# A change to a kernel

A Trainium2 kernel in raw Bass. Each change is traced through the code before it is run; then its result is given, and at the end why.

## The inputs

From the reference program:

~~~python
D_MODEL = 1024
BATCH = 1
SEQ = 256
DEPTH = 1
MEM_LEN = 256
HEAD_DIM = 64
LRU_WIDTH = D_MODEL // 2
LRU_BLOCKS = 8
LRU_BLOCK_W = LRU_WIDTH // LRU_BLOCKS
CONV_W = 4
LRU_C = 8.0
MOBA_HEADS = 4
MOBA_WIDTH = MOBA_HEADS * HEAD_DIM
MOBA_BLOCK = 256
MOBA_TOPK = 3
Q_CHUNK = 128
MEM_HEADS = 4
MEM_WIDTH = MEM_HEADS * HEAD_DIM
MIX_WIDTH = LRU_WIDTH + MOBA_WIDTH + MEM_WIDTH
IN_WIDTH = 2 * LRU_WIDTH + 3 * MOBA_WIDTH + MEM_WIDTH
D_FF = ((8 * D_MODEL // 3 + 127) // 128) * 128
NORM_EPS = 1e-6
DEPTH_2 = 2
CHUNK = 64
Q_BLOCK = 128
EPS = 1e-6
MAX_OFFSET = 4096
HG_HEADS = 4
HG_DK = 128
HG_DV = 128
HG_WIDTH = HG_HEADS * HG_DV
MLA_HEADS = 8
MLA_NOPE = 64
MLA_ROPE = 32
MLA_V = 64
MLA_Q_LORA = 384
MLA_KV_LORA = 256
MLA_DQK = MLA_NOPE + MLA_ROPE
MLA_WIDTH = MLA_HEADS * MLA_V
ROPE_BASE = 10000.0
N_EXPERTS = 16
N_GROUPS = 4
EXPERTS_PER_GROUP = N_EXPERTS // N_GROUPS
TOPK_GROUPS = 1
TOP_K = 2
D_EXPERT = 512
IN_COLS = int(sum(IN_SIZES))
_drawn_inputs = setup_inputs
def setup_inputs(seed=0):
    out = dict(first_inputs(seed))
    for name, value in second_inputs(seed + 1).items():
        if name != "x":
            out[name + "_2"] = value
    return out
def setup_inputs(seed=0):
    import zlib
    import numpy as np
    out = dict(_drawn_inputs(seed))
    spreads = {}
    factors = {'ffn1_norm': 3.167,
     'mix_norm': 4.784,
     'mem_norm': 8.0,
     'lru_a_b': 27.211,
     'lru_x_b': 21.348,
     'moba_q_norm': 6.528,
     'moba_k_norm': 4.124,
     'mem_q_norm': 5.165,
     'mem_k_norm': 8.0,
     'ffn2_norm': 3.191,
     'norm1_g_2': 4.068,
     'hg_lb_logits_2': 4.631,
     'hg_norm_g_2': 29.069,
     'q_norm_g_2': 21.704,
     'kv_norm_g_2': 19.268,
     'final_g_2': 8.724,
     'lru_conv_b': 3.359,
     'norm2_g_2': 8.0,
     'router_bias_2': 8.0}
    for name, (base, spread) in spreads.items():
        noise = np.random.default_rng([zlib.crc32(name.encode()), seed]).standard_normal(out[name].shape)
        drawn = base * np.exp(spread * noise) if base else spread * noise
        out[name] = __import__('jax').numpy.asarray(drawn.astype(out[name].dtype))
    for name, factor in factors.items():
        out[name] = (out[name] * factor).astype(out[name].dtype)
    return out
~~~

## The kernel

This version passes the check below. Parts that the changes do not touch are left out, as marked.

~~~python
from contextlib import ExitStack
import numpy as np
import concourse.bass as bass
from concourse import mybir
F32 = mybir.dt.float32
F32R = mybir.dt.float32r
I32 = mybir.dt.int32
U8 = mybir.dt.uint8
ALU = mybir.AluOpType
ACT = mybir.ActivationFunctionType
AX = mybir.AxisListType
P = 128
# ... lines 13 to 55 left out
def build(nc, a):
    ctx = ExitStack()
    with ctx:
# ... lines 59 to 62 left out
        bank = [ctx.enter_context(nc.psum_tensor(f"bank{i}", [P, 512], F32)) for i in range(8)]
# ... lines 64 to 74 left out
        ones = sb("ones", [P, P])
# ... lines 76 to 86 left out
        level_mask = sb("level_mask", [P, 8, P])
# ... lines 88 to 226 left out
        before = view(24096, P)
# ... lines 228 to 232 left out
        fin = level_mask[:, :, :].rearrange("p a b -> p (a b)")
# ... lines 234 to 491 left out
        def _(pool):
# ... lines 493 to 512 left out
            ins.then_inc(s["patterns"], 1)
# ... lines 514 to 545 left out
            pool.memset(level_mask[:, 0:7, :], 0.0)
# ... lines 547 to 549 left out
            for n, L in enumerate(LEVELS[:-1]):
                upper.append(level_mask[:, n, :].rearrange("p (m two c) -> p m two c", two=2, c=L)[:, :, 1, :])
# ... lines 552 to 560 left out
            link(pool.memset(level_mask[:, 7, :], 0.0))
            pool.affine_select(out=level_mask[:, 7, :], in_=level_mask[:, 7, :], compare_op=ALU.not_equal, fill=1.0,
                               base=0, pattern=[[-1, P]], channel_multiplier=1).then_inc(s["patterns"], 1)
# ... lines 564 to 578 left out
        def _(act):
# ... lines 580 to 599 left out
            def norm(between=None, behind=None):
                A(stat[:, 5, 31:32], ones[:, 0:1], ACT.Sqrt)
# ... lines 602 to 820 left out
            A(stat[:, 5, 31:32], ones[:, 0:1], ACT.Sqrt)
# ... lines 822 to 1052 left out
        def _(pe):
# ... lines 1054 to 1352 left out
                                             start=first and hl == 0, stop=last and hl == 1)
                        else:
                            for c in range(2):
                                ins = mm(acc[2 * t + c][:, :], put_narrow[c * HALF:(c + 1) * HALF, t * P:(t + 1) * P],
                                         ye_half[c * HALF:(c + 1) * HALF, :], start=first, stop=last)
                    ins.then_inc(s["scattered"], 1)
                def turn_hidden(e, i=0):
                    pe.wait_ge(s["m_prod"], TURN * i + (NE * l + e + 1))
                    for j in range(slots_of(e) // QUART):
                        ins = tr(bank[4][:, j * P:(j + 1) * P], hid[:, j * P:(j + 1) * P], ident[:, :])
                    ins.then_inc(s["m_hidT"], 1)
                def spread(b):
                    for n in range(4):
                        if b:
                            pe.wait_ge(s["pos_out"], 8 * l + n + 1)
                        for ee in range(2):
                            ins = mm(bank[n][:, ee * SEQ:(ee + 1) * SEQ], sel_r[0:NE, 8 * b + 2 * n + ee, :], posT[0:NE, :],
                                     start=True, stop=True)
                        ins.then_inc(s["pos_bc"], 1)
                def gate_up(e, i=0):
                    pe.wait_ge(s["w_slot"], TURN * i + (NE * l + e + 1))
                    rows("g0", e, bank[4], 0, i)
                    rows("g1", e, bank[4], 1, i)
                    rows("u1", e, bank[5], 1, i)
                def expert(e, i=0):
                    rows("u0", e, bank[5], 0, i)
                    weights(e, i)
                    down(e - 1, i)
                    gate_up(e, i)
                    scatter(e - 1, i)
                    turn_hidden(e, i)
                gather()
                pe.wait_ge(s["xg_act"], (KC // 2) * l + 1)
                weights(0)
                pe.wait_ge(s["xg_act"], (KC // 2) * (l + 1))
                order_rows(l, bank[6])
                pe.wait_ge(s["xg_dve"], (KC // 2) * l + 1)
                rows("u0", 0, bank[5], 0)
                gate_up(0)
                pe.wait_ge(s["routed"], 3 * l + 2)
                for t in range(T):
                    tr(bank[0][0:NE, t * P:(t + 1) * P], slot_no[:, t * NE:(t + 1) * NE], ident[:, :])
                    ins = tr(bank[0][0:NE, SEQ + t * P:SEQ + (t + 1) * P], rt[:, 15, t * NE:(t + 1) * NE], ident[:, :])
                ins.then_inc(s["pos_turned"], 1)
                pe.wait_ge(s["posT"], 4 * l + 3)
                for t in range(T):
                    ins = mm(bank[7][:, t * NE:(t + 1) * NE], combT_sparse[:, t * P:(t + 1) * P], turned_order[0:NE, :],
                             start=True, stop=True)
                ins.then_inc(s["pos_turned"], 1)
                spread(0)
                turn_hidden(0)
                spread(1)
                down(0)
                rows("u0", 1, bank[5], 0)
                pe.wait_ge(s["posT"], 4 * (l + 1))
                weights(1)
                gate_up(1)
                pe.wait_ge(s["pos_out"], 8 * l + 8)
                scatter(0, first=True)
                turn_hidden(1)
                with pe.Fori(0, (NE - 4) // TURN) as i:
                    for e in (2, 3, 4):
                        expert(e, i)
                expert(14)
                expert(15)
                down(NE - 1)
                scatter(NE - 1, last=True)
                pe.wait_ge(s["scattered"], NE * (l + 1))
                pe.sem_inc(s["acc_quarter"], 1)
            def ada_sums(l, out):
                pe.wait_ge(s["ada_sum"], ADA_OPS * (l + 1))
                for n, (row, half) in enumerate((4 * q + r, half) for q in range(3) for half in range(2) for r in range(4)):
                    g = 32 * (row % 4)
                    m = 2 * row + half
                    ins = mm(out[g:g + 32, half * FB:(half + 1) * FB], row_pick[:, 12 - row:44 - row], ada_cols(m),
                             start=n < 4, stop=n >= 16, skip_group_check=True)
                ins.then_inc(s["ada_turned"], 1)
            def ada_turn(l, out):
                pe.wait_ge(s["ada_rows"], l + 1)
                pe.wait_ge(s["small_in"], 1)
# ... lines 1433 to 1441 stand in the diff
                    ins = mm(out[half][:, :], ones[:, :], diag[:, 4 * half:4 * half + 4, :], start=True, stop=True)
                ins.then_inc(s["gate_bc"], 1)
            pe.wait_ge(s["ident"], 1)
            turn(range(2))
            pe.wait_ge(s["rows_in"], 16 * (N_ROW_DMA - N_ROW_HW))
            pe.wait_ge(s["rows_in_hw"], 16 * N_ROW_HW)
            for t in range(2):
                tr(bank[0][:, t * P:(t + 1) * P], prow[:, t, :], ident[:, :])
            for l in range(LAYERS):
                ins = tr(bank[1][:, l * 48:(l + 1) * 48], abrow[0:48, l, :], ident[0:48, 0:48])
            ins.then_inc(s["prowT"], 1)
            turn(range(2, KC))
            n1 = DFF // FB
            ffn("ffn1", n1, 0, 0)
            pe.wait_ge(s["product"], n1)
            turn_memory()
            pe.wait_ge(s["x"], 2)
            ada_sums(0, bank[0])
            mem_product("mem_kv0", bank[1])
            pe.wait_ge(s["x"], 4)
            mem_product("mem_kv1", bank[2])
            turn()
            by_feature("w_in0", bank[3], hT_lo, turned=1)
            by_feature("w_in1", bank[4], hT_lo)
            by_feature("w_in2", bank[5], hT_lo)
            by_feature("w_in3", bank[6], hT_lo)
            by_token("w_in4", bank[7], hT_lo)
            pe.wait_ge(s["qk_in"], 1)
            by_token("w_in5", bank[1], hT_lo)
            pe.wait_ge(s["v_out"], 1)
            by_token("w_in6", bank[2], hT_lo)
            pe.wait_ge(s["xl"], 1)
            by_token("w_in7", bank[3], hT_lo)
            pe.wait_ge(s["small_loads"], SMALL_IN)
            pe.wait_ge(s["mix_step_dve"], MIX_STEP["lru_xb"])
            pe.wait_ge(s["xl"], 2)
            pe.wait_ge(s["v_out"], 2)
            pe.wait_ge(s["qk_in"], 2)
            for g in range(2):
                for c in range(LC):
                    ins = mm(bank[2 + 2 * g + c // 2][:, (c % 2) * SEQ:(c % 2 + 1) * SEQ], lru_w_all[:, g, c, :],
                             xb[:, c, :], start=True, stop=True)
            ins.then_inc(s["lru_gates"], 1)
            pe.wait_ge(s["mix_step_dve"], MIX_STEP["qkn"])
            pe.wait_ge(s["lru_ri"], 1)
            rows_ = xn[:, :, :].rearrange("p t d -> p (t d)")
            for w in range(4):
                for pair in range(2):
                    for t in range(T):
                        ins = tr(QK_BANK[w][:, pair * SEQ + t * P:pair * SEQ + (t + 1) * P],
                                 rows_[:, w * 512 + t * 256 + pair * P:w * 512 + t * 256 + (pair + 1) * P], ident[:, :])
            ins.then_inc(s["qkT"], 1)
            pe.wait_ge(s["qk_act"], 1)
            pe.wait_ge(s["mix_step_dve"], MIX_STEP["qk_dve"])
            for att in range(2):
                for t in range(T):
                    keys = P if att == 0 and t == 0 else SEQ
                    for par in range(2):
                        if att and t and par:
                            pe.wait_ge(s["att_bank"], 1)
                        for pair in range(2):
                            ins = mm(S_BANK[att][2 * t + par][:, pair * keys:(pair + 1) * keys],
                                     qkT[par * HD:(par + 1) * HD, 2 * att, pair, t * P:(t + 1) * P],
                                     qkT[par * HD:(par + 1) * HD, 2 * att + 1, pair, 0:keys], start=True, stop=True)
                    ins.then_inc(s["att_s"], 1)
            pe.wait_ge(s["att_p"], 1)
            for c in range(12):
                h, (t, kb) = c // 3, ((0, 0), (1, 0), (1, 1))[c % 3]
                ins = tr(PT_BANK[0][c // 4][:, (c % 4) * P:(c % 4 + 1) * P], att_p[:, 2 * h + t, kb * P:(kb + 1) * P], ident[:, :])
            ins.then_inc(s["att_pT"], 1)
            pe.wait_ge(s["att_p"], 2)
            for h in range(4):
                for t in range(T):
                    for kb in range(T):
                        ins = tr(PT_BANK[1][h][:, kb * SEQ + t * P:kb * SEQ + (t + 1) * P],
                                 att_p[:, 8 + 2 * h + t, kb * P:(kb + 1) * P], ident[:, :])
            ins.then_inc(s["att_pT"], 1)
            pe.wait_ge(s["moba_pT_out"], 1)
            for h in range(4):
                o = (h % 2) * HD
                out = PT_BANK[0][0][o:o + HD, (h // 2) * SEQ:(h // 2 + 1) * SEQ]
                mm(out, v2[:, 0, 0, h * HD:(h + 1) * HD], moba_pT[:, 3 * h * P:(3 * h + 2) * P], start=True, stop=False)
                ins = mm(out[:, P:SEQ], v2[:, 0, 1, h * HD:(h + 1) * HD], moba_pT[:, (3 * h + 2) * P:(3 * h + 3) * P], start=False, stop=True)
            ins.then_inc(s["att_pv"], 1)
            pe.wait_ge(s["mix_step_dve"], MIX_STEP["mem_pT_out"])
            for h in range(4):
                for kb in range(T):
                    o = (h % 2) * HD
                    ins = mm(PT_BANK[1][0][o:o + HD, (h // 2) * SEQ:(h // 2 + 1) * SEQ],
                             v2[:, 1, kb, h * HD:(h + 1) * HD], mem_pT[:, h, kb, :], start=kb == 0, stop=kb == T - 1)
            ins.then_inc(s["att_pv"], 1)
            pe.wait_ge(s["mix_heads"], 1)
            for n in (2, 3, 0, 1):
                if n == 0:
# ... lines 1536 to 1546 stand in the diff
                if l == 0:
                    ada_sums(1, bank[3])
                by_feature(f"proj6.{l}", bank[2], hT_lo_l)
                if l == 0:
                    ada_turn(1, bank[7])
                by_feature(f"proj7.{l}", bank[3], hT_lo_l)
                by_feature(f"proj2.{l}", bank[4], hT_lo_l)
                by_feature(f"proj3.{l}", bank[5], hT_lo_l)
                by_token(f"proj4.{l}", bank[6], hT_lo_l)
                pe.wait_ge(s["mod"], 2)
                by_token(f"proj5.{l}", bank[7], hT_lo_l)
                pe.wait_ge(s["h_act"], 3 * l + 1)
                by_token(f"misc0.{l}", bank[0], hT_lo_l)
                by_token(f"misc1.{l}", bank[1], hT_lo_l)
                pe.wait_ge(s["h_act"], 3 * l + 2)
                by_token(f"misc2.{l}", bank[2], hT_lo_l)
                by_token(f"gates0.{l}", bank[3], hT_lo_l)
                pe.wait_ge(s["latents"], run)
                for k in range(5):
                    for t in range(T):
                        ins = tr(bank[k // 2][:, (k % 2) * SEQ + t * P:(k % 2) * SEQ + (t + 1) * P],
                                 misc[:, t, k * P:(k + 1) * P], ident[:, :])
                ins.then_inc(s["cT"], 1)
                pe.wait_ge(s["cT_out"], 2 * l + 1)
                pe.wait_ge(s["h_act"], 3 * l + 3)
                pe.wait_ge(s["h_dve"], 3 * l + 3)
                for n in range(2):
                    pos = place[f"q_up{n}.{l}"]
                    landed(pos)
                    w = slot_view(pos, 3 * QL)
                    for t in range(T):
                        for k in range(3):
                            ins = mm(bank[4 + 2 * n + t][:, 0:QL], cT[:, k, t * P:(t + 1) * P], w[:, k, :],
                                     start=k == 0, stop=k == 2)
                    ins.then_inc(tiles_used, 1)
                pe.wait_ge(s["gates"], 8 * l + 1)
                pos = place[f"kv_up.{l}"]
                rows_product(pos, cT[:, 3:5, :], bank[0:4], True, True)
                pe.wait_ge(s["cT_out"], 2 * run)
                pe.wait_ge(s["rope"], 2 * run)
                def mla_turn(half, src, event):
                    for h in range(4 * half, 4 * half + 4):
                        for t in range(T):
                            ins = tr(T_BANK[h % 4 // 2][0:DQK, (h % 2) * SEQ + t * P:(h % 2) * SEQ + (t + 1) * P],
                                     src[:, t, h, :], ident[:, :])
                    ins.then_inc(s[event], 1)
                def mla_scores(part):
                    for h in (range(MH), range(4), range(4, MH))[part]:
                        t, keys = (1, SEQ) if part else (0, P)
                        at = (h % 4 if part else h) * keys
                        ins = mm(T_BANK[at // 512][:, at % 512:at % 512 + keys], qT96[0:DQK, h, t * P:(t + 1) * P],
                                 kT96[h // 4][0:DQK, h % 4, 0:keys], start=True, stop=True)
                    ins.then_inc(s["mla_s"], 1)
                def second_pT(half, out):
                    for n in range(8):
                        ins = tr(out[n // 4][:, (n % 4) * P:(n % 4 + 1) * P],
                                 p_second[:, 4 * half + n // 2, (n % 2) * P:(n % 2 + 1) * P], ident[:, :])
                    ins.then_inc(s["mla_pT"], 1)
                def mla(n):
                    if n < 2:
                        if n:
                            pe.wait_ge(s["mla_qk"], 4 * l + 1)
                        mla_turn(n, q96, "mla_turned")
                    elif n < 4:
                        if n == 2:
                            pe.wait_ge(s["mla_qk"], 4 * l + 2)
                        else:
                            pe.wait_ge(s["mla_qk"], 4 * l + 3)
                        mla_turn(n - 2, k96, "mla_turned")
                    elif n < 7:
                        if n == 4:
                            pe.wait_ge(s["mla_qk"], 4 * l + 4)
                        else:
                            pe.wait_ge(s["mla_max"], 3 * l + n - 4)
                        mla_scores(n - 4)
                    else:
                        pe.wait_ge(s["mla_max"], 3 * l + 3)
                        pe.wait_ge(s["mla_p"], 3 * l + 1)
                        for h in range(MH):
                            ins = tr(T_BANK[h // 4][:, (h % 4) * P:(h % 4 + 1) * P], p_first[:, h, :], ident[:, :])
# ... lines 1627 to 1638 left out
                        pe.wait_ge(s["level_added"], 9 * l + n)
                        left = right = hy[:, :].rearrange("p (h s) -> p h s", h=HGH)
                    for t in range(T):
                        for h in range(HGH):
                            ins = mm(bank[4 + t][:, h * P:(h + 1) * P], left[:, h, t * P:(t + 1) * P],
                                     right[:, h, t * P:(t + 1) * P], start=True, stop=True)
                    ins.then_inc(s["level"], 1)
                    mla(n)
                pe.wait_ge(s["gates"], 8 * l + 7)
                pe.wait_ge(s["mla_p"], 3 * l + 2)
                second_pT(0, P_BANK)
                pe.wait_ge(s["hy"], 8 * l + 8)
                pe.wait_ge(s["level_added"], 9 * l + 8)
                y = hy[:, :].rearrange("p (h s) -> p h s", h=HGH)
                for h in range(HGH):
                    ins = mm(bank[4][:, h * P:(h + 1) * P], y[:, h, 0:P], y[:, h, P:SEQ], start=True, stop=True)
                ins.then_inc(s["level"], 1)
                pe.wait_ge(s["pT_act"], 2 * l + 1)
                pe.wait_ge(s["mla_p"], 3 * l + 3)
                second_pT(1, T_BANK)
                pe.wait_ge(s["level_added"], 9 * l + 9)
                vh_ = vh[:, :, :].rearrange("p t (h c) -> p t h c", h=HGH)
                for h in range(HGH):
                    mm(bank[4][:, h * P:(h + 1) * P], attT[:, 0, h, :], vh_[:, 0, h, :], start=True, stop=True)
                for h in range(HGH):
                    mm(bank[5][:, h * P:(h + 1) * P], attT[:, 1, h, :], vh_[:, 1, h, :], start=True, stop=False)
                    ins = mm(bank[5][:, h * P:(h + 1) * P], attT[:, 2, h, :], vh_[:, 0, h, :], start=False, stop=True)
                ins.then_inc(s["hg_o"], 1)
                pe.wait_ge(s["gates"], 8 * l + 8)
                pe.wait_ge(s["pT_act"], 2 * l + 2)
                pe.wait_ge(s["pT_dve"], run)
                for h in range(MH):
                    o, at = (h % 2) * MV, (h // 2 % 2) * SEQ
                    out = bank[h // 4][o:o + MV, at:at + SEQ]
                    mm(out[:, 0:P], vm[:, 0, h, :], pT_first[:, h, :], start=True, stop=True)
                    for kb in range(T):
                        ins = mm(out[:, P:SEQ], vm[:, kb, h, :], pT_second[:, h, kb, :], start=kb == 0, stop=kb == T - 1)
                ins.then_inc(s["mla_pv"], 1)
                pe.wait_ge(s["ymT_lo"], run)
                for n in range(2):
                    rows_parts(f"br_b{n}.{l}", [z[:, 2 * n:2 * n + 2, :] for z in ymT_parts], bank[4:8], n == 0, n == 1)
                    if n == 0:
                        pe.wait_ge(s["oa_rows"], run)
                        for h in range(HGH):
                            for t in range(T):
                                ins = tr(bank[2 + h // 2][:, (h % 2) * SEQ + t * P:(h % 2) * SEQ + (t + 1) * P],
                                         oa[:, t, h * P:(h + 1) * P], ident[:, :])
                        ins.then_inc(s["oaT"], 1)
                pe.wait_ge(s["oaT_lo"], run)
                for n in range(2):
                    rows_parts(f"br_a{n}.{l}", [z[:, 2 * n:2 * n + 2, :] for z in oaT_parts], acc, n == 0, n == 1,
                               "br_half" if n else None)
                for t in range(T):
                    pe.wait_ge(s["merged"], T * l + t + 1)
                    for k in range(KC):
                        ins = tr(bank[4 + k // 2][:, (k % 2) * SEQ + t * P:(k % 2) * SEQ + (t + 1) * P],
                                 merged[:, t, k * P:(k + 1) * P], ident[:, :])
                        if t and k % 2:
                            ins.then_inc(s["mergedT"], 1)
                for n in range(4):
                    pe.wait_ge(s["mT_dve"], 4 * l + n + 1)
                    rows_parts(f"w_out{n}.{l}", [z[:, 2 * n:2 * n + 2, :] for z in mT_parts], acc, n == 0, n == 3,
                               by_quarter=n == 3)
                    if n == 1:
                        pe.wait_ge(s["mT_dve"], 4 * l + 3)
                        for k in range(4):
                            for g in range(4):
                                mm(bank[6][32 * g:32 * g + 32, 4 * k:4 * k + 4], ident[:, k::4], modc[:, l, 24 + g:40:4],
                                   start=True, stop=True)
                        gate_rows(2 * l + 1, bank[4:6])
                pe.wait_ge(s["x"], 14 + 8 * l)
                gate_rows(2 * l + 2, bank[0:2])
                turn(by_row=True)
                have_hT(6 + 2 * l)
                pe.wait_ge(s["small_loads"], SMALL_IN)
                for k in range(KC):
                    g = 32 * (k % 4)
                    ins = mm(bank[3][g:g + 32, 0:SEQ], router[:, k, :], hT[:, k, :], start=k < 4, stop=k >= 4, skip_group_check=True)
                ins.then_inc(s["logit_groups"], 1)
                pe.wait_ge(s["logit_rows"], run)
# ... lines 1719 to 1725 stand in the diff
                pe.wait_ge(s["gbc"], 2 * l + 2)
                twice = member[:, 0:NE].unsqueeze(1).broadcast_to([P, 2, NE])
                mm(bank[1][:, NE:3 * NE].rearrange("p (a e) -> p a e", a=2), ones[:, :], twice, start=True, stop=False,
                   skip_group_check=True)
# ... lines 1730 to 1736 stand in the diff
                with pe.If(fits_):
                    sparse(l)
                with pe.Else():
                    order_rows(l, bank[3])
                    for t in range(T):
                        ins = tr(bank[2][0:NE, t * P:(t + 1) * P], rt[:, 15, t * NE:(t + 1) * NE], ident[:, :])
                    ins.then_inc(s[f"full_pe.{l}"], 1)
                    pe.wait_ge(s[f"full_dve.{l}"], 1)
                    for e in range(NE):
                        ins = mm(bank[e // 2][:, (e % 2) * SEQ:(e % 2 + 1) * SEQ], sel[0:NE, e, :], combT[:, :],
                                 start=True, stop=True)
                    ins.then_inc(s[f"full_pe.{l}"], 1)
                    pe.wait_ge(s[f"full_act.{l}"], 1)
                    pe.wait_ge(s[f"full_dve.{l}"], 2)
                    every_token(l)
                    pe.sem_inc(s["acc_quarter"], 4)
                    if l < LAYERS - 1:
                        for name, n in SLOT_COUNTS["pe"]:
                            pe.sem_inc(s[name], n)
        @block.vector
        def _(v):
            done = [0]
            def link(ins):
                done[0] += 1
                ins.then_inc(s["dve_chain"], 1)
                v.wait_ge(s["dve_chain"], done[0])
            ts, tt, stt, cp = v.tensor_scalar, v.tensor_tensor, v.scalar_tensor_tensor, v.tensor_copy
            M, AD = ALU.mult, ALU.add
            def used(name):
                v.wait_ge(tiles_used, place[name] + 1)
            roots = [0]
            def inverse_root(n, width, meanwhile=None):
                roots[0] += 1
                ts(stat[:, 1, 0:n], stat[:, 0, 0:n], 1.0 / width, EPS, M, AD).then_inc(s["ms"], 1)
                if meanwhile:
                    meanwhile()
                v.wait_ge(s["root"], roots[0])
                link(v.reciprocal(stat[:, 3, 0:n], stat[:, 2, 0:n]))
                link(tt(stat[:, 6, 0:n], stat[:, 3, 0:n], stat[:, 3, 0:n], M))
                link(tt(stat[:, 6, 0:n], stat[:, 6, 0:n], stat[:, 1, 0:n], M))
                link(ts(stat[:, 6, 0:n], stat[:, 6, 0:n], -0.5, 1.5, M, AD))
                link(tt(stat[:, 3, 0:n], stat[:, 3, 0:n], stat[:, 6, 0:n], M))
            squares = [0]
            invs = [0]
            by_row = lambda z: z.rearrange("p t (h q k) -> p (t h) q k", h=2, k=4)
            as_rows = lambda z: z.rearrange("p t (h k q) -> p (t h) q k", h=2, k=4)
            def mean_square(t):
                squares[0] += 1
                roots[0] += 1
                v.wait_ge(s["sq"], 2 * squares[0])
                stt(stat[:, 2, t:t + 1], stat[:, 0, t:t + 1], EPS, stat[:, 1, t:t + 1], AD, AD).then_inc(s["ms"], 1)
            def scale_of(t):
                ms, root, inv, fix = [stat[:, n, t:t + 1] for n in (2, 3, 4, 6)]
                v.wait_ge(s["root"], roots[0])
                link(v.reciprocal(inv, root))
                link(stt(fix, inv, inv, ms, M, M))
                link(ts(fix, fix, -0.5, 1.5, M, AD))
                invs[0] += 1
                tt(inv, inv, fix, M).then_inc(s["inv"], 1)
                v.wait_ge(s["inv"], invs[0])
                c = slice(0, 512)
                ts(xn[:, t, c], x[:, t, c], inv, None, M).then_inc(s["xn"], 1)
            def both_scales():
                scale_of(0)
                mean_square(1)
                scale_of(1)
            def normalise(src, dst):
                for t in range(T):
                    ins = v.tensor_tensor_reduce(dst[:, t, :], src[:, t, :], src[:, t, :], 1.0, 0.0, M, AD,
                                                 stat[:, 0, t:t + 1])
                link(ins)
                inverse_root(T, D)
                for t in range(T):
                    ins = ts(dst[:, t, :], src[:, t, :], stat[:, 3, t:t + 1], None, M)
                return ins
            def turn(run, dst, scale, bias):
                for k in range(KC - 2, KC):
                    if k % 2 == 0:
                        v.wait_ge(s["xnT"], 4 * (run - 1) + k // 2 + 1)
                    src = bank[4 + k // 2][:, (k % 2) * SEQ:(k % 2 + 1) * SEQ]
# ... lines 1817 to 2062 left out
            def rope_angles():
                v.wait_ge(s["patterns"], 2)
# ... lines 2065 to 2086 left out
            v.memset(ones[:, :], 1.0)
# ... lines 2088 to 2240 left out
            v.wait_ge(s["patterns"], 2)
            for l in range(LAYERS):
# ... lines 2243 to 2338 left out
                def add_level(n, mask):
                    v.wait_ge(s["level"], 9 * l + n + 1)
                    m = level_mask[:, mask, :].unsqueeze(1).broadcast_to([P, HGH, P])
                    here = level_mask[:, mask, :].bitcast(I32).unsqueeze(1).broadcast_to([P, HGH, P])
# ... lines 2343 to 2514 left out
                link(v.tensor_tensor_scan(off_f[:, 0, :], ones[:, 0:NE], count, 0.0, M, AD))
# ... lines 2516 to 2588 left out
~~~

## The check

Each version is built for the chip and then run in the instruction-level simulator with its race detector on. The run must end, and the outputs must be finite and agree with the reference within bounds. A version can fail by a data race, a semaphore race, a deadlock, NaN or inf, wrong values, a read of memory that it has not written, or a refusal by the build. The simulator fills memory that was never written with NaN and refuses most reads of bytes that still belong to an earlier tile.

## Change 1, to the kernel above

~~~diff
--- before.py
+++ after.py
@@ -1433,9 +1433,9 @@
                 for q in range(4):
                     ins = mm(out[:, 12 * q:12 * q + 12], ada_rows[:, q * P:(q + 1) * P], group_sum[:, 0:12], start=True, stop=True)
                 ins.then_inc(s["ada_turned"], 1)
-            def keep_clock(n):
+            def keep_clock(n, moving=level_mask[:, 0:4, :]):
                 for _ in range(n):
-                    mm(bank[7][:, :], ones[:, :], x[:, 0, 0:512], start=True, stop=True)
+                    mm(bank[7][:, :], ones[:, :], moving, start=True, stop=True)
             def gate_rows(run, out):
                 pe.wait_ge(s["diag"], run)
                 for half in range(2):
@@ -1536,11 +1536,14 @@
                     pe.wait_ge(s["mix_step_dve"], MIX_STEP["mix_lru"])
                 rows_product(place[f"w_out{n}"], mixT[:, 2 * n:2 * n + 2, :], MIX_ACC, n == 2, n == 1, by_quarter=n == 1)
             ada_turn(0, bank[0])
+            pe.wait_ge(s["patterns"], 2)
+            keep_clock(1)
             turn()
             pe.wait_ge(s["mod"], 1)
             ffn("ffn2", n1, n1, 2)
             for l in range(LAYERS):
                 run = l + 1
+                keep_clock(5 if l else 2)
                 turn()
                 by_feature(f"proj0.{l}", bank[0], hT_lo_l, turned=3 + l)
                 by_feature(f"proj1.{l}", bank[1], hT_lo_l)
@@ -1719,7 +1722,7 @@
                 for t in range(T):
                     ins = mm(bank[2][:, t * NE:(t + 1) * NE], small_a[:, 0, t * P:(t + 1) * P], group_sum[:, :], start=True, stop=True)
                 ins.then_inc(s["logits"], 1)
-                keep_clock(3)
+                keep_clock(3, x[:, 0, 0:512])
                 pe.wait_ge(s["member"], run)
                 pe.wait_ge(s["slot_patterns"], run)
                 member = rt[:, 14, :]
@@ -1730,7 +1733,7 @@
                 mm(bank[1][:, 0:2 * NE], before, member, start=False, stop=False, skip_group_check=True)
                 mm(bank[1][:, 2 * NE:3 * NE], ones[:, :], member[:, NE:2 * NE], start=False, stop=True, skip_group_check=True)\
                     .then_inc(s["counts"], 1)
-                keep_clock(4)
+                keep_clock(4, x[:, 0, 0:512])
                 pe.wait_ge(s["fits"], run)
                 pe.wait_ge(s["combine"], run)
                 fits_ = pe.value_load(fits[0:1, 0:1], min_val=0, max_val=1)
~~~

### Trace

1. The hunks in order.
 - `keep_clock` gains `moving=level_mask[:, 0:4, :]`. It still writes all of `bank[7]`, with `ones` stationary.
 - After `ada_turn(0, bank[0])`, a PE wait `patterns >= 2` and `keep_clock(1)` are added.
 - At each layer's start, `keep_clock(5 if l else 2)` is added.
 - The two router calls pass `x[:, 0, 0:512]` explicitly.

2. Is the new operand legal? `level_mask` is `[P, 8, P]`, so `0:4` gives 4 × 128 = 512 moving columns, and the output is 512 fp32 = 2048 bytes, one bank. The shape pairing matches `mm(out[half][:, :], ones[:, :], diag[:, 4 * half:4 * half + 4, :], ...)`. The Trainium skill allows 128 × 512 moving for every dtype and an output of one bank. The default is evaluated at the `def`, after `level_mask` exists. Whether `mm` reinterprets the dtype is left out. The two router calls keep their former operand, so their behaviour is unchanged.

3. Are the masks written before the first read? Pool runs `pool.memset(level_mask[:, 0:7, :], 0.0)`, fills the levels, then does `link(pool.memset(level_mask[:, 7, :], 0.0))` and an `affine_select` with `.then_inc(s["patterns"], 1)`. The earlier increment is at `ins.then_inc(s["patterns"], 1)`, so value 2 belongs to the final mask. The printed `link` precedes that last instruction; the fills between are left out. The vector queue relies on the same value, `v.wait_ge(s["patterns"], 2)`, before its mask reads. `ones` is already used by PE in earlier products, but the printed lines do not show which wait covers its vector memset. No unwritten mask is visible here.

4. Can the added wait be met by other increments, or never be met? Two increments are printed, both on the pool queue, and the threshold is their total. Nothing printed makes the pool's setup depend on PE work after `ada_turn(0)`. PE consumes no semaphore in the wait, so the later vector waits still see 2.

5. `fin = level_mask[:, :, :].rearrange(...)` aliases the new operand. Could a write to `fin` meet a PE read? The first calls run 1 and 2 matmuls before layer 0's levels. The last call runs 5 at the start of layer 1, while `add_level` in layer 1 still needs `level_mask[:, mask, :]` afterwards. Those vector steps wait `level >= 9 * 1 + n + 1`, values issued by later PE matmuls, and PE matmuls complete in program order. A correct `fin` writer must come after those mask uses, hence after the five reads. The `fin` writer itself is left out. At layer 0 no correct writer can destroy masks needed by layer 1. The alias gives no printed fault.

6. Is `bank[7]` free at `keep_clock(1)`? The last explicit earlier writer is `by_token("w_in4", bank[7], hT_lo)`; attention then uses `QK_BANK`, `S_BANK` and `PT_BANK`, and the mixer ends in `MIX_ACC`. Their bank numbers are left out. `ada_turn(0, bank[0])` waits for `ada_rows` and `small_in`, not for evacuation of `MIX_ACC`. If `bank[7]` belongs to `MIX_ACC`, the new matmul precedes the protection that `turn()` may give and races its reader. The Trainium skill states that TensorE and another engine on one bank and quadrant collide. The printed text shows only that `bank[0]` is written there, not whether `bank[7]` is in the list. This suspicion remains open.

7. At `l = 0`, two matmuls follow `ffn2`. After `ffn1`, `x >= 2` precedes bank 0 and `x >= 4` precedes bank 2, so the residual sums appear to occupy banks 0 to 3. The gate products must be consumed before the last down product, although the body of `ffn` is left out. `turn` itself uses banks 4 to 7: the vector handles k = 6 and 7 through `bank[4 + k // 2]`, which is bank 7. Those reads must finish before hT feeds `ffn2`. No live reader of bank 7 is printed after it.

8. At `l = 1`, five matmuls follow the expert branch. In `sparse`, `mm(bank[7][:, t * NE:(t + 1) * NE], ...)` is long past, and the final `scatter` consumes the evacuated expert result before `pe.wait_ge(s["scattered"], NE * (l + 1))`. The scatter destination is `acc`, used beside `bank[4:8]` in the branch products. The dense branch's end is left out. All new matmuls use `start=True`; the following `turn` writes bank 7 on the same PE queue, whose PSUM writes land in issue order. No accumulation group spans either placement, and no value in the dummy output is consumed.

9. The riskiest new access is the single write of `bank[7]` before the second feed-forward, as `MIX_ACC` is not printed; a data race would be its form. The mask read is closed by `pe.wait_ge(s["patterns"], 2)`, and the choice of masks avoids reading `x` while it changes. The printed lines show no certain fault, so the forecast is a pass with the bank question weighing against it.

Verdict before the run: it passes the check (chance of passing: 68 in 100).

### Result

The version passed the check. It also gave the right result on a Trainium2 chip.

## Why change 1 passed

A near version failed with a data race:

~~~text
RaceCondition: Single-core race (core 0)
READ(sb_level_mask) without proper synchronization with prior op WRITE(sb_level_mask) which is Pool instruction #60, but this READ is only synchronized with Pool instructions through #38.
Prior Instruction I-1157 :  PL Memset out=[dt.float32@sb_level_mask_set:[[1024, 128], [1, 896]]] mode=Const constant=0 
Current Instruction I-4298 :  PE Matmult out=[dt.float32@bank7_set:[[512, 128], [1, 512]]] in=[dt.float32@sb_level_mask_set:[[1024, 128], [1, 512]], dt.float32@sb_ones_set:[[128, 128], [1, 128]]] start_tensor_calc=True stop_tensor_calc=True tile_size=(128, 128) tile_position=(0, 0) 
~~~

From that version to this one:

~~~diff
--- before.py
+++ after.py
@@ -1537,4 +1537,5 @@
                 rows_product(place[f"w_out{n}"], mixT[:, 2 * n:2 * n + 2, :], MIX_ACC, n == 2, n == 1, by_quarter=n == 1)
             ada_turn(0, bank[0])
+            pe.wait_ge(s["patterns"], 2)
             keep_clock(1)
             turn()
~~~

The weakest point is the first PE read of `level_mask`, in `keep_clock(1)`. Pool writes the operand, since `0:4` lies inside `pool.memset(level_mask[:, 0:7, :], 0.0)`. The line that keeps it right is `pe.wait_ge(s["patterns"], 2)`. Two increments of `patterns` are printed, both on Pool; the second is on the `affine_select` of mask 7, after the memset and fills.

Rule, from the skill page on the GPSIMD engine: a Pool instruction completes only when all eight cores are done, and each core starts an instruction after its share of the previous one. That `affine_select` spans all of `level_mask[:, 7, :]`, so its increment also covers the earlier mask writes.

The near version differs by this single wait. Its message names the memset, I-1157 (896 columns, Pool #60), against a PE matmul, I-4298 (512 mask columns into `bank7`), with PE synchronized with Pool only through #38. Which event gave PE #38 is not printed. Later `keep_clock` calls follow on the same PE queue, so one wait serves them all.

The router calls pass `x[:, 0, 0:512]` explicitly and keep their old operand. The chip run gave the right result for this version; the near version on a chip is not run.

The trace in hindsight. The forecast was right. Step 3's remark that `ones` is already used by PE in earlier products has no printed support: every printed PE product with `ones` comes after `keep_clock(1)` on the queue. Step 3 decided it: the second `patterns` increment follows the mask writes, and step 9 names the wait as the closing line. The near version's message confirms that pairing, although step 9 ranked `bank[7]` above it as the riskiest access.

Step 6 left `bank[7]` open because `MIX_ACC` is left out; the passing run settles that for the simulator. Step 7's "appear to occupy banks 0 to 3" is a guess about `ffn`. Step 5 rests on an unseen `fin` writer being correct, and step 8 on left-out parts of `scatter` and the dense branch.

To carry over. When a filler matmul is given a new operand that another engine writes, find the semaphore value that the last relevant write, or a later compute instruction of that engine, raises and check that the matmul's own queue waits for it, directly or through another engine, before the first read.
